# A change to a kernel

A Trainium2 kernel in Tile for eight cores. Each change is traced through the code before it is run; then its result is given, and at the end why.

## The inputs

From the reference program:

~~~python
D_MODEL = 1024
BATCH = 1
SEQ = 256
DEPTH = 2
HEAD_DIM = 64
RWKV_HEADS = (D_MODEL // 2) // HEAD_DIM
FOX_HEADS = (D_MODEL // 2) // HEAD_DIM
RWKV_WIDTH = RWKV_HEADS * HEAD_DIM
FOX_WIDTH = FOX_HEADS * HEAD_DIM
MIX_WIDTH = RWKV_WIDTH + FOX_WIDTH
DECAY_LORA = int(max(32, round(1.8 * RWKV_WIDTH ** 0.5 / 32) * 32))
AAA_LORA = int(max(32, round(1.8 * RWKV_WIDTH ** 0.5 / 32) * 32))
GATE_LORA = int(max(32, round(0.6 * RWKV_WIDTH ** 0.8 / 32) * 32))
RWKV_COLS = 3 * RWKV_WIDTH + DECAY_LORA + AAA_LORA + GATE_LORA
FOX_COLS = 3 * FOX_WIDTH + FOX_HEADS
IN_COLS = RWKV_COLS + FOX_COLS
FOX_BLOCK = 128
CONV_WIDTH = 31
D_FF = 2816
N_EXPERTS = 8
TOP_K = 2
D_FF_EXPERT = 3584
LN_EPS = 1e-5
GN_EPS = 64e-5
DEEPNORM_ALPHA = (2.0 * DEPTH) ** 0.25
DEEPNORM_BETA = (8.0 * DEPTH) ** -0.25
N_EVEN = (DEPTH + 1) // 2
N_ODD = DEPTH // 2
kernel_name = "hybrid_rwkv7_fox_conformer_moe_deepnorm"
~~~

## The kernel

This version passes the check below. Parts that the changes do not touch are left out, as marked.

~~~python
import math
import numpy as np
import concourse.bass as bass
from concourse import mybir
F32 = mybir.dt.float32
BF16 = mybir.dt.bfloat16
F32R = mybir.dt.float32r
U32 = mybir.dt.uint32
ACT = mybir.ActivationFunctionType
ALU = mybir.AluOpType
AX = mybir.AxisListType
ALPHA = 4.0 ** 0.25
LN_EPS = 1e-5
GN_EPS = 64e-5
KAPPA = -math.exp(-0.5)
NB = 7
FFB = 512
def input_shard_spec():
    ax = ("core_a", "core_b", "hbm")
    return {
        "rwkv_w0": (None, ax),
        "rwkv_w_up": (None, None, ax),
        "rwkv_a0": (None, ax),
        "rwkv_a_up": (None, None, ax),
        "rwkv_g_up": (None, None, ax),
        "rwkv_k_k": (None, ax, None),
        "rwkv_k_a": (None, ax, None),
        "rwkv_r_k": (None, ax, None),
        "rwkv_gn_g": (None, ax, None),
        "rwkv_gn_b": (None, ax, None),
        "fox_b_f": (None, ax),
        "ffn_w_gate": (None, None, ax),
        "ffn_w_up": (None, None, ax),
        "ffn_w_down": (None, ax, None),
        "conv_w_dw": (None, None, ax),
        "conv_b_dw": (None, ax),
        "moe_w_gate": (None, ax, None, None),
        "moe_w_up": (None, ax, None, None),
        "moe_w_down": (None, ax, None, None),
    }
def _tables():
    i = np.arange(128)
    s, t = i[:, None], i[None, :]
    up = (s < t)
    upi = (s <= t)
    def within(b):
        return (s // b) == (t // b)
    u16 = up & within(16)
    off = [up & within(2 * b) & ~within(b) for b in (16, 32, 64)]
    ident = np.eye(128)
    masks = [ident, up, upi]
    for m in [u16] + off:
        masks += [m, m.T]
    sel = np.zeros((128, 64))
    for r in range(8):
        for p in range(16):
            for h in range(2):
                sel[16 * r + p, 32 * h + 16 * h + p] = 1.0
    neg = np.where(t > s, -1e30, 0.0)
    ones_up = up.astype(np.float64)
    qe = np.zeros((128, 128))
    for j in range(4):
        qe[j, 32 * j:32 * j + 32] = 1.0
    tb = np.concatenate([m.astype(np.float64) for m in masks] + [sel, neg, ones_up, np.ones((128, 128)), qe], axis=1)
    quarter = np.where((s % 32) == (t % 32), 0.25, 0.0)
    iota = np.tile(np.arange(256)[None, :], (128, 1))
    tf = np.concatenate([ident, np.ones((128, 128)), quarter, iota], axis=1).astype(np.float32)
    return tb, tf
def kernel(tc, ins, outs):
    import ml_dtypes
    nc = tc.nc
    out = outs[0]
    tb_np, tf_np = _tables()
    tb_d = nc.inline_tensor(tb_np.astype(ml_dtypes.bfloat16), name="tabb")
    tf_d = nc.inline_tensor(tf_np, name="tabf")
    NTB = tb_np.shape[1]
    NTF = tf_np.shape[1]
    pid_s = nc.sync.partition_id()
    pid_a = nc.scalar.partition_id()
    pid_g = nc.gpsimd.partition_id()
    I = {k: v for k, v in ins.items()}
    big_cm = tc.sbuf_pool(name="big", bufs=1)
    big = big_cm.__enter__()
    ps_cm = tc.psum_pool(name="ps", bufs=8)
    psp = ps_cm.__enter__()
    cnt = [0]
    def ps(dt=F32):
        cnt[0] += 1
        n = 512 if dt == F32 else 1024
        return psp.tile([128, n], dt, name="ps%d" % cnt[0], tag="ps")
    BLK = 8192
    class Region:
        def __init__(self, base, size):
            self.base, self.size, self.cur = base, size, 0
        def tile(self, shape, dt, name):
            nb = int(np.prod(shape[1:])) * (4 if dt in (F32, U32, F32R) else 2)
            nb = (nb + 31) // 32 * 32
            assert self.cur + nb <= self.size, (name, self.cur, nb, self.size)
            t = big.tile(list(shape), dt, name=name, offset=self.base + self.cur)
            self.cur += nb
            return t
        def reset(self, at=0):
            self.cur = at
    MW = 18 * BLK
    misc = Region(MW, 206 * 1024 - MW)
    regE = Region(5 * BLK, 8 * BLK)
    regC = Region(13 * BLK, 5 * BLK)
    PT = misc.tile
    TB = PT([128, NTB], BF16, "TB")
    TF = PT([128, NTF], F32, "TF")
    o = 0
    mk = {}
    TBO = {}
    for nme in ("ident", "up", "upi", "u16", "u16L", "o16", "o16L", "o32", "o32L", "o64", "o64L"):
        mk[nme] = TB[:, o:o + 128]
        TBO[nme] = o
        o += 128
    sel = [TB[:, o:o + 32], TB[:, o + 32:o + 64]]
    o += 64
    mk["neg"] = TB[:, o:o + 128]
    mk["cup"] = TB[:, o + 128:o + 256]
    onesb = TB[:, o + 256:o + 384]
    qe = TB[0:4, o + 384:o + 512]
    identb = mk["ident"]
    identf, onesf, quarter, iota = TF[:, 0:128], TF[:, 128:256], TF[:, 256:384], TF[:, 384:640]
    X3 = PT([128, 2, 1024], BF16, "X3")
    regZ = Region(misc.base + misc.cur, 28 * 512)
    misc.cur += 28 * 512
    ZT = regZ.tile
    D2 = [None, None]
    D2[1] = PT([128, 2, 1024], BF16, "D2b")
    d1 = [ZT([32, 8, 128], BF16, "d1a"), PT([32, 8, 128], BF16, "d1b")]
    pp = PT([128, 2, 1024], BF16, "pp")
    yall = PT([128, 2, 128], BF16, "yall")
    x_own = ZT([32, 1024], BF16, "x_own")
    lnq = PT([128, 9, 256], BF16, "lnq")
    pcol = PT([128, 60], BF16, "pcol")
# ... lines 138 to 146 left out
    wA = regE.tile([128, 8, 545], BF16, "wA")
    xs = regE.tile([128, 2, 1024], BF16, "xs")
    xT = regE.tile([128, 8, 256], BF16, "xT")
    w_out = regE.tile([128, 8, 1024], BF16, "w_out")
    fg = regE.tile([128, 8, 352], BF16, "fg")
    fu = regE.tile([128, 8, 352], BF16, "fu")
    fd = regE.tile([128, 3, 1024], BF16, "fd")
    X1 = regE.tile([128, 2, 1024], BF16, "X1")
    x1T = regE.tile([128, 8, 256], BF16, "x1T")
    D2[0] = misc.tile([128, 2, 1024], BF16, "D2a")
    RT = regC.tile
# ... lines 158 to 160 left out
    x_d = I["x"]
    win = I["mix_w_in"]
    mu_d = I["rwkv_mu"]
    def col(c, p0, n, src, eng=None, w=1):
        (eng or nc.gpsimd).dma_start(out=pcol[p0:p0 + n, c:c + w], in_=src)
    def colv(src1d):
        return src1d.unsqueeze(1)
    def wseg(dst, src):
        nc.sync.dma_start(out=wA[:, :, dst[0]:dst[1]], in_=src.rearrange("(c p) f -> p c f", p=128))
    iot8 = PT([128, 8], F32, "iot8")
    nc.gpsimd.iota(iot8[:], [[1, 8]], base=0, channel_multiplier=0, allow_small_or_imprecise_dtypes=True)
    mhalf = PT([128, 1], F32, "mhalf")
    nc.vector.memset(pcol[:], 0.0)
    nc.vector.memset(mhalf[:], -0.5)
    onesr = RT([64, 256], F32, "onesr")
    nc.vector.memset(onesr[:], 1.0)
    nc.scalar.dma_start(out=TB[:, 0:128], in_=tb_d[:, 0:128])
    for h in range(2):
        nc.sync.dma_start(out=xs[:, h, :], in_=x_d[0, h * 128:(h + 1) * 128, :])
    wseg((192, 352), win[0, :, 1536:1696])
    wseg((128, 192), win[0, :, bass.ds(pid_s * 64 + 1024, 64)])
    wseg((0, 64), win[0, :, bass.ds(pid_s * 64 + 512, 64)])
    wseg((64, 128), win[0, :, bass.ds(pid_s * 64, 64)])
    col(1, 64, 64, colv(mu_d[0, 1536:1600]))
    col(1, 0, 64, colv(mu_d[0, bass.ds(pid_g * 64 + 1024, 64)]))
    nc.gpsimd.dma_start(out=w_up[64:96, :], in_=I["rwkv_w_up"][0])
    nc.gpsimd.dma_start(out=w_up[96:128, :], in_=I["rwkv_a_up"][0])
    col(0, 0, 64, colv(mu_d[0, bass.ds(pid_g * 64 + 512, 64)]))
    col(0, 64, 64, colv(mu_d[0, bass.ds(pid_g * 64, 64)]))
    col(2, 0, 96, colv(mu_d[0, 1600:1696]))
    nc.gpsimd.dma_start(out=g_up[:], in_=I["rwkv_g_up"][0])
    col(26, 0, 1, colv(I["fox_b_f"][0, :]), nc.scalar)
    nc.scalar.dma_start(out=wA[:, :, 544:545], in_=win[0, :, bass.ds(pid_a + 3232, 1)].rearrange("(c p) f -> p c f", p=128))
    col(3, 0, 64, colv(I["rwkv_w0"][0, :]), nc.scalar)
    col(4, 0, 64, colv(I["rwkv_a0"][0, :]), nc.scalar)
# ... lines 196 to 210 left out
    for h in range(2):
        nc.sync.dma_start(out=x_own[16 * h:16 * h + 16, :], in_=x_d[0, bass.ds(pid_s * 16 + 128 * h, 16), :])
    nc.sync.dma_start(out=fg[:], in_=I["ffn_w_gate"][0].rearrange("(c p) f -> p c f", p=128))
    nc.sync.dma_start(out=fu[:], in_=I["ffn_w_up"][0].rearrange("(c p) f -> p c f", p=128))
    nc.sync.dma_start(out=fd[:, 0:2, :], in_=I["ffn_w_down"][0, 0:256, :].rearrange("(c p) f -> p c f", p=128))
    nc.sync.dma_start(out=fd[0:96, 2, :], in_=I["ffn_w_down"][0, 256:352, :])
    names = ["mix_ln_g", "mix_ln_b", "ffn_ln_g", "ffn_ln_b", "conv_b_pw2", "conv_post_ln_g", "conv_post_ln_b", "moe_ln_g", "moe_ln_b"]
    for n, nm in enumerate(names):
        nc.sync.dma_start(out=lnq[:, n, :], in_=I[nm][0].rearrange("(j f) -> j f", j=4).unsqueeze(1).broadcast_to([4, 32, 256]))
    col2 = PT([128, 60], BF16, "pcol2")
    pc2 = PT([128, 60], F32, "pc2")
    nc.vector.memset(col2[:], 0.0)
    nc.sync.dma_start(out=col2[:, 0:1], in_=colv(I["conv_b_pw1"][0, bass.ds(pid_s * 128, 128)]))
    nc.sync.dma_start(out=col2[:, 1:2], in_=colv(I["conv_b_pw1"][0, bass.ds(pid_s * 128 + 1024, 128)]))
    nc.sync.dma_start(out=col2[:, 2:10], in_=I["conv_ln_g"][0].rearrange("(c p) -> p c", p=128))
    nc.sync.dma_start(out=col2[:, 10:18], in_=I["conv_ln_b"][0].rearrange("(c p) -> p c", p=128))
    nc.sync.dma_start(out=col2[:, 18:49], in_=I["conv_w_dw"][0].rearrange("j c -> c j"))
    bdw = PT([1, 128], BF16, "bdw")
    nc.sync.dma_start(out=bdw[:], in_=I["conv_b_dw"][:, :])
    nc.sync.dma_start(out=wr[:], in_=I["moe_w_router"][0].rearrange("(c p) e -> p c e", p=128))
    eid = PT([128, 1], F32, "eid")
    nc.sync.dma_start(out=eid[:], in_=iot8[:, bass.ds(pid_s, 1)])
    gblk, ublk, dblk = [], [], []
    wgd = I["moe_w_gate"][0, 0].rearrange("(c p) f -> p c f", p=128)
    wud = I["moe_w_up"][0, 0].rearrange("(c p) f -> p c f", p=128)
    wdd = I["moe_w_down"][0, 0].rearrange("(c p) f -> p c f", p=128)
    def gate(d, g):
        if g is not None:
            tc.add_manual_dep(d.ins, g.ins.name, mybir.DependencyInfo(mybir.DependencyClass.Sync, mybir.DependencyReason.DATA), reason="pace")
    def load_blk(i, g=None):
        t = big.tile([128, 8, 512], BF16, name="blk%d" % i, offset=(i % 18) * BLK)
        if i < 14:
            b = i // 2
            src = (wgd if i % 2 == 0 else wud)[:, :, b * FFB:(b + 1) * FFB]
            (gblk if i % 2 == 0 else ublk).append(t)
            gate(nc.sync.dma_start(out=t[:], in_=src), g)
        else:
            b = i - 14
            dblk.append(t)
            gate(nc.sync.dma_start(out=t[:].rearrange("p a b -> p (a b)").rearrange("p (c f) -> p c f", c=4), in_=wdd[:, 4 * b:4 * b + 4, :]), g)
    for i in range(3):
        load_blk(i)
    cc_cm = tc.collective(
        replica_groups=[list(range(8))],
        shared_outs=[d1[0][:], X1[:], D2[0][:], d1[1][:], X3[:], D2[1][:]], sems=8)
    mm = nc.tensor.matmul
    tr = nc.tensor.transpose
    def transpose_x(src, dst, dve=False):
        for hc in range(2):
            for h in range(2):
                pt = ps(BF16)
                for c in range(4):
                    cc_ = hc * 4 + c
                    g_ = tr(pt[:, c * 128:(c + 1) * 128], src[:, h, cc_ * 128:(cc_ + 1) * 128], identb)
                o_ = dst[:, hc * 4:hc * 4 + 4, h * 128:(h + 1) * 128]
                i_ = pt[:, 0:512].rearrange("p (c t) -> p c t", c=4)
                if h == 0 or dve:
                    nc.vector.tensor_copy(o_, i_)
                else:
                    nc.scalar.copy(o_, i_)
        return g_
# ... lines 272 to 275 left out
    transpose_x(xs, xT, dve=True)
    def proj(c0, n, pout, po=0):
        for c in range(8):
            mm(pout[po:po + n, 0:256], wA[:, c, c0:c0 + n], xT[:, c, :], start=(c == 0), stop=(c == 7))
# ... lines 280 to 284 left out
    nc.vector.tensor_scalar(hw[0:64, 3:4], pc[0:64, 6:7], -0.5, 1.0, ALU.mult, ALU.add)
    def shift(pg, n, ci, dst):
        nc.scalar.activation(dst[0:n, :], pg[0:n, 0:256], ACT.Identity, scale=omu[0:n, ci:ci + 1])
        return nc.vector.scalar_tensor_tensor(dst[0:n, 1:256], pg[0:n, 0:255], pc[0:n, ci:ci + 1], dst[0:n, 1:256], ALU.mult, ALU.add)
# ... lines 289 to 329 left out
    KH = KAPPA * 0.5
# ... lines 331 to 367 left out
    KR = RT([64, 2, 2, 128], F32R, "KR")
    def c2(ap):
        return ap.rearrange("p (c t) -> p c t", c=2)
    Bn = RT([64, 256], F32R, "Bn")
# ... lines 372 to 382 left out
    for i in range(2):
        mm(pM[i][:, 128:256], KR[:, i, 0, :], Bn[:, ch[i]], start=True, stop=True)
        mm(pM[i][:, 0:128], Bn[:, ch[i]], KR[:, i, 0, :], start=True, stop=True)
    def two(ap):
        return ap.rearrange("p (a t) -> p a t", a=2)
    ML = [[None] * 4 for _ in range(2)]
    LO = [[None] * 3 for _ in range(2)]
# ... lines 390 to 395 left out
    PP = [[RT3([128, 2, 128], F32R, "PP%d_%d" % (i, l)) for l in range(2)] for i in range(2)]
    WV = [ML[0][0], ML[1][0]]
# ... lines 398 to 405 left out
    for i in range(2):
        nc.gpsimd.tensor_tensor(PP[i][0][:], ML[i][0][:], identf.unsqueeze(1).broadcast_to([128, 2, 128]), ALU.add)
    def ev(i, o_, i_):
        if i == 0:
            nc.vector.tensor_copy(o_, i_)
        else:
            nc.scalar.copy(o_, i_)
    cur = [0, 0]
    def diag2(p):
        return p[:].rearrange("p (a t) -> p a t", a=4)[:, 0:4:3, :]
    def addP(i, lA, rA, lB, rB, last=False):
        pq = ps()
        old, new = PP[i][cur[i]], PP[i][1 - cur[i]]
# ... lines 419 to 426 left out
        src = pq[:, 0:128] if last else diag2(pq)
        d = new[:, 0, :] if last else new[:]
        o_ = old[:, 0, :] if last else old[:]
# ... lines 430 to 434 left out
    def upd(i, ml):
        old = PP[i][cur[i]]
        addP(i, ml[:, 1, :], fl(old[:]), old[:, 0, :], fl(ml[:]))
    def sqr(i, lv):
        o_ = ML[i][lv]
        pm = ps()
        mm(pm[:, 0:256], o_[:, 1, :], fl(o_[:]), start=True, stop=True)
        mm(pm[:, 256:512], o_[:, 0, :], fl(o_[:]), start=True, stop=True)
        ev(i, ML[i][lv + 1][:], diag2(pm))
    def mW(i, l):
        old = PP[i][cur[i]]
        pm = ps()
        mm(pm[:, 0:256], LO[i][l][:, 1, :], fl(old[:]), start=True, stop=True)
        mm(pm[:, 256:512], LO[i][l][:, 0, :], fl(old[:]), start=True, stop=True)
        ev(i, WV[i][:], diag2(pm))
    def mP(i, l):
        old = PP[i][cur[i]]
        addP(i, old[:, 1, :], fl(WV[i][:]), old[:, 0, :], fl(WV[i][:]), last=(l == 2))
    fxs = [None, None]
    def fox1(h):
# ... lines 455 to 463 left out
        Pe = regE.tile([128, 256], BF16, "Pe%d" % h)
# ... lines 465 to 467 left out
    def fox2(h):
        n, fs, Pe = fxs[h]
        pT = ps(BF16)
        for kb in range(h + 1):
            tr(pT[:, 128 * kb:128 * kb + 128], Pe[:, 128 * kb:128 * kb + 128], identb)
        PeT = regE.tile([128, 256], BF16, "PeT%d" % h)
        nc.vector.tensor_copy(PeT[:, 0:n], pT[:, 0:n])
        fxs[h] = (n, fs, PeT)
    def fox3(h):
        n, fs, PeT = fxs[h]
        pO = ps()
        for kb in range(h + 1):
            mm(pO[:, 0:64], PeT[:, 128 * kb:128 * kb + 128], vf[:, kb, :], start=(kb == 0), stop=(kb == h))
        nc.vector.tensor_scalar(yall[:, h, 64:128], pO[:, 0:64], fs[:, 2:3], None, ALU.mult)
    msch = tc.manual_schedule(engines={mybir.EngineType.PE})
# ... lines 483 to 516 left out
    VBK = RT3([128, 4, 64], F32R, "VBK")
# ... lines 518 to 549 left out
    U = RT3([128, 2, 64], F32R, "U")
# ... lines 551 to 585 left out
        py = ps()
# ... lines 587 to 593 left out
        pw_i = nc.gpsimd.tensor_tensor(st6[:, i, 7:8], st6[:, i, 7:8], mhalf[:], ALU.pow)
# ... lines 595 to 598 left out
    S_ = cc.sems
    def exchange(k, dst, src, **kw):
        inc = cc.remote_dma_broadcast_einops(dst, src, remote_sem=S_[k], **kw)
        cc.wait_inc(S_[k], inc, acquire=[dst])
# ... lines 603 to 607 left out
    row_g = [None]
    def row_to_T(src, name):
        pt = ps(BF16)
        for c in range(8):
            row_g[0] = tr(pt[:, 32 * c:32 * c + 32], src[:, 128 * c:128 * c + 128] if len(src.shape) == 2 else src[:, c, :], identb[0:32, 0:32])
        return pt
    def dense_q(lT, w):
        pz = ps()
        for j in range(4):
            for c in range(8):
                mm(pz[32 * j:32 * j + 32, 0:256], lT[:, 32 * c:32 * c + 32], w[:, c, 256 * j:256 * j + 256],
                   start=(c == 0), stop=(c == 7), tile_position=(0, 32 * j))
        return pz
    def ln_q(pz, gi, bi):
        nc.vector.tensor_tensor(zq[:], pz[:, 0:256], resid[:], ALU.add)
        nc.vector.bn_stats(sm[:, 0:6], zq[:])
        nc.vector.bn_aggr(sm[:, 6:8], sm[:, 0:6])
        nc.vector.scalar_tensor_tensor(sm[:, 7:8], sm[:, 6:7], sm[:, 6:7], sm[:, 7:8], ALU.mult, ALU.add)
        pst = ps()
        mm(pst[:, 0:2], quarter, sm[:, 6:8], start=True, stop=True)
        nc.vector.tensor_copy(sm[:, 8:10], pst[:, 0:2])
        nc.vector.tensor_tensor(sm[:, 10:11], sm[:, 8:9], sm[:, 8:9], ALU.mult)
        nc.vector.tensor_scalar(sm[:, 11:12], sm[:, 9:10], sm[:, 10:11], LN_EPS, ALU.subtract, ALU.add)
        nc.gpsimd.tensor_tensor(sm[:, 12:13], sm[:, 11:12], mhalf[:], ALU.pow)
        nc.vector.tensor_scalar(zq2[:], zq[:], sm[:, 8:9], sm[:, 12:13], ALU.subtract, ALU.mult)
        nc.vector.tensor_tensor(zq2[:], zq2[:], lnq[:, gi, :], ALU.mult)
        nc.vector.tensor_tensor(xq[:], zq2[:], lnq[:, bi, :], ALU.add)
    def to_rows():
        for half in range(2):
            pw_ = ps()
            for j2 in range(2):
                j = half * 2 + j2
                mm(pw_[0:32, 256 * j2:256 * j2 + 256], identb[:, 32 * j:32 * j + 32], xq[:], start=True, stop=True)
            if half == 0:
                nc.vector.tensor_copy(own32[:, 0:512], pw_[0:32, :])
            else:
                nc.scalar.copy(own32[:, 512:1024], pw_[0:32, :])
    def next_resid(bias=None):
        if bias is None:
            nc.scalar.mul(resid[:], xq[:], ALPHA)
        else:
            nc.vector.scalar_tensor_tensor(resid[:], xq[:], ALPHA, lnq[:, bias, :], ALU.mult, ALU.add)
    aT = PT([128, 256], BF16, "aT")
    pt = row_to_T(d1[0], "y")
    regC.reset()
    pw1 = RT([128, 8, 256], BF16, "pw1")
    X2 = RT([128, 2, 1024], BF16, "X2")
    x2T = RT([128, 8, 256], BF16, "x2T")
    diag = RT([128, 31, 128], BF16, "diag")
    hp = RT([128, 288], BF16, "hp")
    hc = RT([128, 2, 128], BF16, "hc")
    cn = RT([32, 1024], BF16, "cn")
    pw2 = RT([128, 8, 1024], BF16, "pw2")
    w1 = I["conv_w_pw1"]
    for a in range(2):
        gate(nc.sync.dma_start(out=pw1[:, :, 128 * a:128 * a + 128], in_=w1[0, :, bass.ds(pid_s * 128 + 1024 * a, 128)].rearrange("(c p) f -> p c f", p=128)), row_g[0])
    gate(nc.sync.dma_start(out=pw2[:], in_=I["conv_w_pw2"][0].rearrange("(c p) f -> p c f", p=128)), row_g[0])
    with tc.issue_after(pw_i.ins):
        nc.gpsimd.tensor_copy(pc2[:], col2[:])
        for j in range(31):
            nc.gpsimd.tensor_scalar(diag[:, j, :], identb, pc2[:, 18 + j:19 + j], None, ALU.mult)
    nc.vector.tensor_copy(aT[:], pt[:, 0:256])
    pz = dense_q(aT, w_out)
    ln_q(pz, 0, 1)
    to_rows()
    exchange(1, X1[:], own32[:], repeat="R (h p) f -> S (R p) h f", sizes={"h": 2})
    next_resid()
    g1_ = transpose_x(X1, x1T)
    for i in (3, 4, 5):
        load_blk(i, g1_)
    hT = regE.tile([128, 3, 256], BF16, "hTf")
    sg = regE.tile([128, 2, 256], F32, "sgf")
    fw = (128, 128, 96)
    for t in range(3):
        pgu = ps()
        n = fw[t]
        for a, w in enumerate((fg, fu)):
            for c in range(8):
                mm(pgu[0:n, 256 * a:256 * a + 256], w[:, c, 128 * t:128 * t + n], x1T[:, c, :], start=(c == 0), stop=(c == 7))
        nc.scalar.activation(sg[0:n, t % 2], pgu[0:n, 0:256], ACT.Silu)
        nc.vector.tensor_tensor(hT[0:n, t, :], sg[0:n, t % 2], pgu[0:n, 256:512], ALU.mult)
    for h in range(2):
# ... lines 690 to 699 left out
    def sum_q(D):
        pz = ps()
        for j in range(4):
            for h in range(2):
                row_g[0] = mm(pz[32 * j:32 * j + 32, 0:256], sel[h], D[:, h, 256 * j:256 * j + 256], start=(h == 0), stop=(h == 1), tile_position=(0, 32 * j))
        return pz
# ... lines 706 to 713 left out
    S_ = [None] * 3 + list(cc.sems)
# ... lines 715 to 741 left out
    nc.vector.bn_aggr(sm[0:32, 28:30], sm[0:32, 16:28])
    nc.vector.tensor_scalar(sm[0:32, 29:30], sm[0:32, 29:30], LN_EPS, None, ALU.add)
    nc.gpsimd.tensor_tensor(sm[0:32, 30:31], sm[0:32, 29:30], mhalf[0:32, :], ALU.pow)
    nc.vector.tensor_scalar(cn[:], dd, sm[0:32, 28:29], sm[0:32, 30:31], ALU.subtract, ALU.mult)
    pt = row_to_T(cn, "cn")
    for i in (12, 13, 14):
        load_blk(i, row_g[0])
    aT2 = PT([128, 256], BF16, "aT2")
    for c in range(8):
        nc.scalar.activation(aT2[:, 32 * c:32 * c + 32], pt[:, 32 * c:32 * c + 32], ACT.Silu, scale=pc2[:, 2 + c:3 + c], bias=pc2[:, 10 + c:11 + c])
    pz = dense_q(aT2, pw2)
    ln_q(pz, 5, 6)
    to_rows()
    exchange(5, X3[:], own32[:], repeat="R (h p) f -> S (R p) h f", sizes={"h": 2})
    next_resid()
    x3T = big.tile([128, 8, 256], BF16, name="x3T", offset=misc.base + misc.cur)
    misc.cur += 4096
    g5_ = transpose_x(X3, x3T)
    for i in range(15, 21):
        load_blk(i, g5_ if i < 18 else None)
    plg = ps()
    for h in range(2):
        for c in range(8):
            mm(plg[:, 8 * h:8 * h + 8], x3T[:, c, 128 * h:128 * h + 128], wr[:, c, :], start=(c == 0), stop=(c == 7))
    rt = PT([128, 2, 32], F32, "rt")
    ri = PT([128, 2, 8], U32, "ri")
    gm = PT([128, 2, 2], F32, "gm")
    for h in range(2):
        nc.vector.tensor_copy(rt[:, h, 0:8], plg[:, 8 * h:8 * h + 8])
        nc.vector.max(rt[:, h, 8:16], rt[:, h, 0:8])
        nc.vector.max_index(ri[:, h], rt[:, h, 8:16], rt[:, h, 0:8])
    for h in range(2):
        nc.vector.tensor_copy(rt[:, h, 16:18], ri[:, h, 0:2])
        nc.vector.tensor_scalar(rt[:, h, 18:20], rt[:, h, 16:18], eid[:, 0:1], None, ALU.is_equal)
        nc.vector.tensor_tensor(rt[:, h, 20:21], rt[:, h, 8:9], rt[:, h, 9:10], ALU.subtract)
        nc.scalar.activation(rt[:, h, 21:22], rt[:, h, 20:21], ACT.Tanh, scale=0.5)
        nc.vector.tensor_scalar(rt[:, h, 22:23], rt[:, h, 21:22], 0.5, 0.5, ALU.mult, ALU.add)
        nc.vector.tensor_scalar(rt[:, h, 23:24], rt[:, h, 21:22], -0.5, 0.5, ALU.mult, ALU.add)
        nc.vector.tensor_tensor(rt[:, h, 24:26], rt[:, h, 22:24], rt[:, h, 18:20], ALU.mult)
        nc.vector.tensor_tensor(gm[:, h, 0:1], rt[:, h, 18:19], rt[:, h, 19:20], ALU.add)
        nc.vector.tensor_tensor(gm[:, h, 1:2], rt[:, h, 24:25], rt[:, h, 25:26], ALU.add)
    gmb = PT([128, 2], BF16, "gmb")
    nc.vector.tensor_copy(gmb[:], gm[:, :, 0])
    ppos = ps()
    mm(ppos[:, 0:1], mk["cup"], gmb[:, 0:1], start=True, stop=True)
    mm(ppos[:, 1:2], mk["cup"], gmb[:, 1:2], start=True, stop=False)
    mm(ppos[:, 1:2], onesb, gmb[:, 0:1], start=False, stop=True)
    pos = PT([128, 2], F32, "pos")
    nc.vector.tensor_copy(pos[:], ppos[:, 0:2])
    pct = ps()
    mm(pct[0:1, 0:1], gmb[:, 0:1], onesb[:, 0:1], start=True, stop=False)
    mm(pct[0:1, 0:1], gmb[:, 1:2], onesb[:, 0:1], start=False, stop=True)
    cnti = PT([1, 1], mybir.dt.int32, "cnti")
    nc.vector.tensor_scalar(cnti[:], pct[0:1, 0:1], 1.0, None, ALU.max)
    SR = {}
    for e in (nc.tensor, nc.vector, nc.scalar):
        nreg = e.value_load(cnti[0:1, 0:1], min_val=1, max_val=256)
        SR[e] = e.shape_register(0)
        e.move_shape([SR[e]], [[(1, nreg)]])
    def dy(e, ap):
        return ap.shape_from_register(SR[e])
    Pd = PT([128, 2, 256], BF16, "Pd")
    Pg = PT([128, 2, 256], BF16, "Pg")
    for h in range(2):
        nc.vector.tensor_scalar(Pd[:, h, :], iota, pos[:, h:h + 1], gm[:, h, 0:1], ALU.is_equal, ALU.mult)
        nc.gpsimd.tensor_scalar(Pg[:, h, :], Pd[:, h, :], gm[:, h, 1:2], None, ALU.mult)
    xg = x3T
    for c in range(8):
        pgx = ps()
        for h in range(2):
            mm(dy(nc.tensor, pgx[:, 0:256]), X3[:, h, 128 * c:128 * c + 128], dy(nc.tensor, Pd[:, h, :]), start=(h == 0), stop=(h == 1))
        if c % 2 == 0:
            nc.vector.tensor_copy(dy(nc.vector, xg[:, c, :]), dy(nc.vector, pgx[:, 0:256]))
        else:
            nc.scalar.activation(dy(nc.scalar, xg[:, c, :]), dy(nc.scalar, pgx[:, 0:256]), ACT.Copy)
    PgT = PT([128, 2, 2, 128], BF16, "PgT")
    pgt = ps(BF16)
    for sb in range(2):
        for h in range(2):
            tr(pgt[:, (sb * 2 + h) * 128:(sb * 2 + h) * 128 + 128], Pg[:, h, 128 * sb:128 * sb + 128], identb)
    nc.vector.tensor_copy(PgT[:].rearrange("p a b c -> p (a b c)"), pgt[:, 0:512])
    regZ.reset()
    hm = ZT([128, 28, 256], BF16, "hm")
    sg2 = PT([128, 2, 256], BF16, "sg2")
    up2 = PT([128, 2, 256], BF16, "up2")
    nc.gpsimd.memset(sg2[:], 0.0)
    nc.gpsimd.memset(up2[:], 0.0)
    for t in range(28):
        pgu = ps()
        b, o0 = t // 4, (t % 4) * 128
        for a, w in enumerate((gblk[b], ublk[b])):
            for c in range(8):
                mm(dy(nc.tensor, pgu[:, 256 * a:256 * a + 256]), w[:, c, o0:o0 + 128], dy(nc.tensor, xg[:, c, :]), start=(c == 0), stop=(c == 7))
        nc.scalar.activation(dy(nc.scalar, sg2[:, t % 2]), dy(nc.scalar, pgu[:, 0:256]), ACT.Silu)
        nc.vector.tensor_copy(dy(nc.vector, up2[:, t % 2]), dy(nc.vector, pgu[:, 256:512]))
        nc.vector.tensor_tensor(hm[:, t, :], sg2[:, t % 2], up2[:, t % 2], ALU.mult)
    yT = PT([128, 8, 256], BF16, "yT") if False else x3T
    ysl = D2[0]
    ptr_ = [ps(BF16), ps(BF16)]
    yTt = [PT([128, 256], BF16, "yTt0"), PT([128, 256], BF16, "yTt1")]
    for y_ in yTt:
        nc.gpsimd.memset(y_[:], 0.0)
    for dd_ in range(8):
        py = ps()
        for t in range(28):
            wv = dblk[t // 4][:].rearrange("p a b -> p (a b)").rearrange("p (c f) -> p c f", c=4)
            mm(dy(nc.tensor, py[:, 0:256]), wv[:, t % 4, 128 * dd_:128 * dd_ + 128], dy(nc.tensor, hm[:, t, :]), start=(t == 0), stop=(t == 27))
        nc.vector.tensor_copy(dy(nc.vector, yTt[dd_ % 2][:]), dy(nc.vector, py[:, 0:256]))
        for sb in range(2):
            tr(ptr_[sb][:, 128 * dd_:128 * dd_ + 128], yTt[dd_ % 2][:, 128 * sb:128 * sb + 128], identb)
    ysb = PT([128, 2, 1024], BF16, "ysb") if False else X3
    nc.vector.tensor_copy(ysb[:, 0, :], ptr_[0][:])
    nc.scalar.copy(ysb[:, 1, :], ptr_[1][:])
    for h in range(2):
        for q in range(2):
            pd = ps()
            for sb in range(2):
                mm(pd[:], PgT[:, sb, h, :], ysb[:, sb, 512 * q:512 * q + 512], start=(sb == 0), stop=(sb == 1))
            if q == 0:
                nc.vector.tensor_copy(pp[:, h, 0:512], pd[:])
            else:
                nc.scalar.copy(pp[:, h, 512:1024], pd[:])
    exchange(6, D2[1][:], pp[:], rearrange="R (S p) h f -> S (R p) h f")
    pz = sum_q(D2[1])
    ln_q(pz, 7, 8)
    to_rows()
    exchange(7, D2[0][:], own32[:], repeat="R (h p) f -> S (R p) h f", sizes={"h": 2})
    nc.sync.dma_start(out=out[0].rearrange("(h q) f -> q h f", h=2), in_=D2[0][:])
    cc_cm.__exit__(None, None, None)
    ps_cm.__exit__(None, None, None)
    big_cm.__exit__(None, None, None)
~~~

## The check

Each version is built for the chip and then run in the instruction-level simulator with its race detector on. The run must end, and the outputs must be finite and agree with the reference within bounds. A version can fail by a data race, a semaphore race, a deadlock, NaN or inf, wrong values, a read of memory that it has not written, or a refusal by the build. The simulator fills memory that was never written with NaN and refuses most reads of bytes that still belong to an earlier tile. Tile gives a tile its slot at its first write; tiles of one tag take their slots in the order in which the code first writes them, while other ready work may be reordered; a deadlock over slots is found when the kernel is built. The race detector takes semaphore waits and drains, with what follows from them, as order. Queue order serves between TensorE's matmuls and transposes, except in the row-tile case below; on another engine it does not order a compute instruction's write after an earlier compute instruction's read, whatever the distance. It also counts as data races, when nothing orders them, two engines on one PSUM bank and 32-partition quadrant, reads included; two matmuls from different row tiles of one tiling mode into one bank and quadrant; and two Pool instructions in which different Q7 cores both read or both write the same 16 partitions, the cores being counted from each operand's start partition. A wait on an engine's compute instruction covers its earlier compute instructions. Most reads of SBUF or PSUM bytes last written under another tensor's name are refused, padding included.

## Change 1, to the kernel above

~~~diff
--- before.py
+++ after.py
@@ -34,9 +34,9 @@
         "ffn_w_down": (None, ax, None),
         "conv_w_dw": (None, None, ax),
         "conv_b_dw": (None, ax),
-        "moe_w_gate": (None, ax, None, None),
-        "moe_w_up": (None, ax, None, None),
-        "moe_w_down": (None, ax, None, None),
+        "moe_w_gate": (None, None, None, ax),
+        "moe_w_up": (None, None, None, ax),
+        "moe_w_down": (None, None, ax, None),
     }
 def _tables():
     i = np.arange(128)
@@ -63,8 +63,7 @@
         qe[j, 32 * j:32 * j + 32] = 1.0
     tb = np.concatenate([m.astype(np.float64) for m in masks] + [sel, neg, ones_up, np.ones((128, 128)), qe], axis=1)
     quarter = np.where((s % 32) == (t % 32), 0.25, 0.0)
-    iota = np.tile(np.arange(256)[None, :], (128, 1))
-    tf = np.concatenate([ident, np.ones((128, 128)), quarter, iota], axis=1).astype(np.float32)
+    tf = np.concatenate([ident, np.ones((128, 128)), quarter], axis=1).astype(np.float32)
     return tb, tf
 def kernel(tc, ins, outs):
     import ml_dtypes
@@ -122,7 +121,7 @@
     onesb = TB[:, o + 256:o + 384]
     qe = TB[0:4, o + 384:o + 512]
     identb = mk["ident"]
-    identf, onesf, quarter, iota = TF[:, 0:128], TF[:, 128:256], TF[:, 256:384], TF[:, 384:640]
+    identf, onesf, quarter = TF[:, 0:128], TF[:, 128:256], TF[:, 256:384]
     X3 = PT([128, 2, 1024], BF16, "X3")
     regZ = Region(misc.base + misc.cur, 28 * 512)
     misc.cur += 28 * 512
@@ -170,6 +169,8 @@
     iot8 = PT([128, 8], F32, "iot8")
     nc.gpsimd.iota(iot8[:], [[1, 8]], base=0, channel_multiplier=0, allow_small_or_imprecise_dtypes=True)
     mhalf = PT([128, 1], F32, "mhalf")
+    iotab = PT([128, 256], BF16, "iotab")
+    nc.gpsimd.iota(iotab[:], [[1, 256]], base=0, channel_multiplier=0, allow_small_or_imprecise_dtypes=True)
     nc.vector.memset(pcol[:], 0.0)
     nc.vector.memset(mhalf[:], -0.5)
     onesr = RT([64, 256], F32, "onesr")
@@ -228,26 +229,27 @@
     bdw = PT([1, 128], BF16, "bdw")
     nc.sync.dma_start(out=bdw[:], in_=I["conv_b_dw"][:, :])
     nc.sync.dma_start(out=wr[:], in_=I["moe_w_router"][0].rearrange("(c p) e -> p c e", p=128))
-    eid = PT([128, 1], F32, "eid")
-    nc.sync.dma_start(out=eid[:], in_=iot8[:, bass.ds(pid_s, 1)])
-    gblk, ublk, dblk = [], [], []
-    wgd = I["moe_w_gate"][0, 0].rearrange("(c p) f -> p c f", p=128)
-    wud = I["moe_w_up"][0, 0].rearrange("(c p) f -> p c f", p=128)
-    wdd = I["moe_w_down"][0, 0].rearrange("(c p) f -> p c f", p=128)
     def gate(d, g):
         if g is not None:
             tc.add_manual_dep(d.ins, g.ins.name, mybir.DependencyInfo(mybir.DependencyClass.Sync, mybir.DependencyReason.DATA), reason="pace")
+    blk = {}
+    NSL = 15
     def load_blk(i, g=None):
-        t = big.tile([128, 8, 512], BF16, name="blk%d" % i, offset=(i % 18) * BLK)
-        if i < 14:
-            b = i // 2
-            src = (wgd if i % 2 == 0 else wud)[:, :, b * FFB:(b + 1) * FFB]
-            (gblk if i % 2 == 0 else ublk).append(t)
-            gate(nc.sync.dma_start(out=t[:], in_=src), g)
+        e, k = i // 3, i % 3
+        off = (i % NSL) * BLK
+        if k < 2:
+            if k == 0:
+                t = big.tile([128, 8, 896], BF16, name="blk%d" % i, offset=off)
+            else:
+                t = blk[i - 1]
+            src = I["moe_w_gate" if k == 0 else "moe_w_up"][0, e].rearrange("(c p) f -> p c f", p=128)
+            gate(nc.sync.dma_start(out=t[:, :, 448 * k:448 * k + 448], in_=src), g)
         else:
-            b = i - 14
-            dblk.append(t)
-            gate(nc.sync.dma_start(out=t[:].rearrange("p a b -> p (a b)").rearrange("p (c f) -> p c f", c=4), in_=wdd[:, 4 * b:4 * b + 4, :]), g)
+            t = big.tile([128, 4, 1024], BF16, name="blk%d" % i, offset=off)
+            wd_ = I["moe_w_down"][0, e]
+            gate(nc.sync.dma_start(out=t[:, 0:3, :], in_=wd_[64:448, :].rearrange("(c p) f -> p c f", p=128)), g)
+            gate(nc.sync.dma_start(out=t[:, 3, :], in_=wd_[0:128, :]), g)
+        blk[i] = t
     for i in range(3):
         load_blk(i)
     cc_cm = tc.collective(
@@ -653,19 +655,18 @@
     pw1 = RT([128, 8, 256], BF16, "pw1")
     X2 = RT([128, 2, 1024], BF16, "X2")
     x2T = RT([128, 8, 256], BF16, "x2T")
-    diag = RT([128, 31, 128], BF16, "diag")
     hp = RT([128, 288], BF16, "hp")
     hc = RT([128, 2, 128], BF16, "hc")
+    diag = RT([128, 31, 128], BF16, "diag")
     cn = RT([32, 1024], BF16, "cn")
     pw2 = RT([128, 8, 1024], BF16, "pw2")
     w1 = I["conv_w_pw1"]
     for a in range(2):
         gate(nc.sync.dma_start(out=pw1[:, :, 128 * a:128 * a + 128], in_=w1[0, :, bass.ds(pid_s * 128 + 1024 * a, 128)].rearrange("(c p) f -> p c f", p=128)), row_g[0])
     gate(nc.sync.dma_start(out=pw2[:], in_=I["conv_w_pw2"][0].rearrange("(c p) f -> p c f", p=128)), row_g[0])
-    with tc.issue_after(pw_i.ins):
-        nc.gpsimd.tensor_copy(pc2[:], col2[:])
-        for j in range(31):
-            nc.gpsimd.tensor_scalar(diag[:, j, :], identb, pc2[:, 18 + j:19 + j], None, ALU.mult)
+    nc.vector.tensor_copy(pc2[:], col2[:])
+    for j in range(31):
+        nc.scalar.activation(diag[:, j, :], identb, ACT.Copy, scale=pc2[:, 18 + j:19 + j])
     nc.vector.tensor_copy(aT[:], pt[:, 0:256])
     pz = dense_q(aT, w_out)
     ln_q(pz, 0, 1)
@@ -757,110 +758,189 @@
     x3T = big.tile([128, 8, 256], BF16, name="x3T", offset=misc.base + misc.cur)
     misc.cur += 4096
     g5_ = transpose_x(X3, x3T)
-    for i in range(15, 21):
-        load_blk(i, g5_ if i < 18 else None)
     plg = ps()
     for h in range(2):
         for c in range(8):
             mm(plg[:, 8 * h:8 * h + 8], x3T[:, c, 128 * h:128 * h + 128], wr[:, c, :], start=(c == 0), stop=(c == 7))
+    regS = Region(15 * BLK, 3 * BLK)
     rt = PT([128, 2, 32], F32, "rt")
     ri = PT([128, 2, 8], U32, "ri")
-    gm = PT([128, 2, 2], F32, "gm")
+    me = PT([128, 2, 4, 8], F32, "me")
     for h in range(2):
         nc.vector.tensor_copy(rt[:, h, 0:8], plg[:, 8 * h:8 * h + 8])
         nc.vector.max(rt[:, h, 8:16], rt[:, h, 0:8])
         nc.vector.max_index(ri[:, h], rt[:, h, 8:16], rt[:, h, 0:8])
-    for h in range(2):
-        nc.vector.tensor_copy(rt[:, h, 16:18], ri[:, h, 0:2])
-        nc.vector.tensor_scalar(rt[:, h, 18:20], rt[:, h, 16:18], eid[:, 0:1], None, ALU.is_equal)
-        nc.vector.tensor_tensor(rt[:, h, 20:21], rt[:, h, 8:9], rt[:, h, 9:10], ALU.subtract)
-        nc.scalar.activation(rt[:, h, 21:22], rt[:, h, 20:21], ACT.Tanh, scale=0.5)
-        nc.vector.tensor_scalar(rt[:, h, 22:23], rt[:, h, 21:22], 0.5, 0.5, ALU.mult, ALU.add)
-        nc.vector.tensor_scalar(rt[:, h, 23:24], rt[:, h, 21:22], -0.5, 0.5, ALU.mult, ALU.add)
-        nc.vector.tensor_tensor(rt[:, h, 24:26], rt[:, h, 22:24], rt[:, h, 18:20], ALU.mult)
-        nc.vector.tensor_tensor(gm[:, h, 0:1], rt[:, h, 18:19], rt[:, h, 19:20], ALU.add)
-        nc.vector.tensor_tensor(gm[:, h, 1:2], rt[:, h, 24:25], rt[:, h, 25:26], ALU.add)
-    gmb = PT([128, 2], BF16, "gmb")
-    nc.vector.tensor_copy(gmb[:], gm[:, :, 0])
+    nc.vector.tensor_copy(rt[:, :, 16:18], ri[:, :, 0:2])
+    for h in range(2):
+        for k in range(2):
+            nc.vector.tensor_scalar(me[:, h, k, :], iot8[:], rt[:, h, 16 + k:17 + k], None, ALU.is_equal)
+    mb16 = PT([128, 2, 8], BF16, "mb16")
+    nc.vector.tensor_tensor(me[:, :, 2, :], me[:, :, 0, :], me[:, :, 1, :], ALU.add)
+    nc.vector.tensor_copy(mb16[:], me[:, :, 2, :])
     ppos = ps()
-    mm(ppos[:, 0:1], mk["cup"], gmb[:, 0:1], start=True, stop=True)
-    mm(ppos[:, 1:2], mk["cup"], gmb[:, 1:2], start=True, stop=False)
-    mm(ppos[:, 1:2], onesb, gmb[:, 0:1], start=False, stop=True)
-    pos = PT([128, 2], F32, "pos")
-    nc.vector.tensor_copy(pos[:], ppos[:, 0:2])
+    mm(ppos[:, 0:8], mk["cup"], mb16[:, 0, :], start=True, stop=True)
+    mm(ppos[:, 8:16], mk["cup"], mb16[:, 1, :], start=True, stop=False)
+    mm(ppos[:, 8:16], onesb, mb16[:, 0, :], start=False, stop=True)
     pct = ps()
-    mm(pct[0:1, 0:1], gmb[:, 0:1], onesb[:, 0:1], start=True, stop=False)
-    mm(pct[0:1, 0:1], gmb[:, 1:2], onesb[:, 0:1], start=False, stop=True)
-    cnti = PT([1, 1], mybir.dt.int32, "cnti")
-    nc.vector.tensor_scalar(cnti[:], pct[0:1, 0:1], 1.0, None, ALU.max)
+    for h in range(2):
+        mm(pct[0:1, 0:8], onesb[:, 0:1], mb16[:, h, :], start=(h == 0), stop=(h == 1))
+    cnti = PT([1, 2, 8], mybir.dt.int32, "cnti")
+    cntf = PT([1, 8], F32, "cntf")
+    nc.vector.tensor_scalar(cnti[:, 0, :], pct[0:1, 0:8], 1.0, None, ALU.max)
+    nc.vector.tensor_scalar(cntf[:], pct[0:1, 0:8], 128.5, 511.0, ALU.is_gt, ALU.mult)
+    nc.vector.tensor_scalar(cnti[:, 1, :], cntf[:], 1.0, None, ALU.add)
+    posm = PT([128, 2, 8], F32, "posm")
+    nc.vector.scalar_tensor_tensor(posm[:], ppos[:, 0:16].rearrange("p (h e) -> p h e", h=2), 1.0, me[:, :, 2, :], ALU.add, ALU.mult)
+    nc.vector.tensor_scalar(posm[:], posm[:], -1.0, None, ALU.add)
+    nc.vector.tensor_tensor(rt[:, :, 20:21], rt[:, :, 8:9], rt[:, :, 9:10], ALU.subtract)
+    nc.scalar.activation(rt[:, :, 21:22], rt[:, :, 20:21], ACT.Tanh, scale=0.5)
+    nc.vector.tensor_scalar(rt[:, :, 22:23], rt[:, :, 21:22], 0.5, 0.5, ALU.mult, ALU.add)
+    nc.vector.tensor_scalar(rt[:, :, 23:24], rt[:, :, 21:22], -0.5, 0.5, ALU.mult, ALU.add)
+    for h in range(2):
+        nc.vector.tensor_scalar(me[:, h, 3, :], me[:, h, 0, :], rt[:, h, 22:23], None, ALU.mult)
+        nc.vector.scalar_tensor_tensor(me[:, h, 3, :], me[:, h, 1, :], rt[:, h, 23:24], me[:, h, 3, :], ALU.mult, ALU.add)
+    ghl = PT([128, 2, 8, 2], BF16, "ghl")
+    nc.vector.tensor_copy(ghl[:, :, :, 0], me[:, :, 3, :])
+    nc.vector.tensor_tensor(ghl[:, :, :, 1], me[:, :, 3, :], ghl[:, :, :, 0], ALU.subtract)
     SR = {}
-    for e in (nc.tensor, nc.vector, nc.scalar):
-        nreg = e.value_load(cnti[0:1, 0:1], min_val=1, max_val=256)
-        SR[e] = e.shape_register(0)
-        e.move_shape([SR[e]], [[(1, nreg)]])
-    def dy(e, ap):
-        return ap.shape_from_register(SR[e])
-    Pd = PT([128, 2, 256], BF16, "Pd")
-    Pg = PT([128, 2, 256], BF16, "Pg")
-    for h in range(2):
-        nc.vector.tensor_scalar(Pd[:, h, :], iota, pos[:, h:h + 1], gm[:, h, 0:1], ALU.is_equal, ALU.mult)
-        nc.gpsimd.tensor_scalar(Pg[:, h, :], Pd[:, h, :], gm[:, h, 1:2], None, ALU.mult)
-    xg = x3T
-    for c in range(8):
-        pgx = ps()
+    ci = cnti[:].rearrange("p a e -> p (a e)")
+    for e, et in ((nc.tensor, mybir.EngineType.PE), (nc.vector, mybir.EngineType.DVE), (nc.scalar, mybir.EngineType.Activation)):
+        _, vals = nc.values_load_multi_w_load_instructions(ci, [et], min_val=1, max_val=512, skip_runtime_bounds_check_because="counts are clamped to at least 1 and cannot exceed the 256 tokens; widths are 1 or 512")
+        for x in range(8):
+            rs = [e.shape_register(4 * x + q) for q in range(3)]
+            e.move_shape(rs, [[(1, vals[x])], [(1, vals[8 + x])], [(1, vals[x]), (256, 2)]])
+            SR[e, x] = rs
+    def dy(e, x, ap, k=0):
+        return ap.shape_from_register(SR[e, x][k])
+    Pd = regS.tile([128, 8, 2, 256], BF16, "Pd")
+    PdT = regS.tile([128, 8, 2, 256], BF16, "PdT")
+    xgs = [regS.tile([128, 8, 256], BF16, "xg%d" % q) for q in range(2)]
+    regZ.reset()
+    hms = [ZT([128, 4, 256], BF16, "hm%d" % q) for q in range(2)]
+    sgs = ZT([128, 4, 256], BF16, "sg2")
+    ups = ZT([128, 4, 256], BF16, "up2")
+    gsl = ZT([128, 16], F32, "gsl")
+    ysb = [None] * 8
+    ysb[0] = D2[0]
+    ysb[1] = ZT([128, 2, 1024], BF16, "y1")
+    ysb[2] = x3T[:].rearrange("p a b -> p (a b)").rearrange("p (a b) -> p a b", a=2)
+    nc.gpsimd.memset(sgs[:], 0.0)
+    nc.gpsimd.memset(ups[:], 0.0)
+    for q in range(2):
+        nc.gpsimd.memset(hms[q][64:128, 3, :], 0.0)
+    def disp_mask(x):
         for h in range(2):
-            mm(dy(nc.tensor, pgx[:, 0:256]), X3[:, h, 128 * c:128 * c + 128], dy(nc.tensor, Pd[:, h, :]), start=(h == 0), stop=(h == 1))
-        if c % 2 == 0:
-            nc.vector.tensor_copy(dy(nc.vector, xg[:, c, :]), dy(nc.vector, pgx[:, 0:256]))
-        else:
-            nc.scalar.activation(dy(nc.scalar, xg[:, c, :]), dy(nc.scalar, pgx[:, 0:256]), ACT.Copy)
-    PgT = PT([128, 2, 2, 128], BF16, "PgT")
-    pgt = ps(BF16)
-    for sb in range(2):
-        for h in range(2):
-            tr(pgt[:, (sb * 2 + h) * 128:(sb * 2 + h) * 128 + 128], Pg[:, h, 128 * sb:128 * sb + 128], identb)
-    nc.vector.tensor_copy(PgT[:].rearrange("p a b c -> p (a b c)"), pgt[:, 0:512])
-    regZ.reset()
-    hm = ZT([128, 28, 256], BF16, "hm")
-    sg2 = PT([128, 2, 256], BF16, "sg2")
-    up2 = PT([128, 2, 256], BF16, "up2")
-    nc.gpsimd.memset(sg2[:], 0.0)
-    nc.gpsimd.memset(up2[:], 0.0)
-    for t in range(28):
-        pgu = ps()
-        b, o0 = t // 4, (t % 4) * 128
-        for a, w in enumerate((gblk[b], ublk[b])):
+            nc.vector.tensor_scalar(Pd[:, x, h, :], iotab[:], posm[:, h, x:x + 1], None, ALU.is_equal)
+    def disp_T(x):
+        pt = ps(BF16)
+        for sb in range(2):
+            for h in range(2):
+                tr(pt[:, (sb * 2 + h) * 128:(sb * 2 + h) * 128 + 128], Pd[:, x, h, 128 * sb:128 * sb + 128], identb)
+        nc.scalar.copy(PdT[:, x].rearrange("p a b -> p (a b)"), pt[:, 0:512])
+        pgl = ps()
+        for sb in range(2):
+            for h in range(2):
+                mm(pgl[:, 2 * sb:2 * sb + 2], Pd[:, x, h, 128 * sb:128 * sb + 128], ghl[:, h, x, :], start=(h == 0), stop=(h == 1))
+        pv_ = pgl[:, 0:4].rearrange("p (a b) -> p a b", a=2)
+        nc.vector.reduce_sum(gsl[:, 2 * x:2 * x + 2], pv_, axis=AX.X)
+    def disp(x):
+        xg = xgs[x % 2]
+        for cp in range(4):
+            pgx = ps()
+            for k in range(2):
+                c = 2 * cp + k
+                for h in range(2):
+                    mm(dy(nc.tensor, x, pgx[:, 256 * k:256 * k + 256]), X3[:, h, 128 * c:128 * c + 128], dy(nc.tensor, x, Pd[:, x, h, :]), start=(h == 0), stop=(h == 1))
+            o_, i_ = xg[:, 2 * cp:2 * cp + 2, :], two(pgx[:])
+            if cp % 2 == 0:
+                nc.vector.tensor_copy(dy(nc.vector, x, o_, 2), dy(nc.vector, x, i_, 2))
+            else:
+                nc.scalar.activation(dy(nc.scalar, x, o_, 2), dy(nc.scalar, x, i_, 2), ACT.Copy)
+    def gup(x):
+        xg, hm = xgs[x % 2], hms[x % 2]
+        gu = blk[3 * x]
+        def tile_(po, w):
             for c in range(8):
-                mm(dy(nc.tensor, pgu[:, 256 * a:256 * a + 256]), w[:, c, o0:o0 + 128], dy(nc.tensor, xg[:, c, :]), start=(c == 0), stop=(c == 7))
-        nc.scalar.activation(dy(nc.scalar, sg2[:, t % 2]), dy(nc.scalar, pgu[:, 0:256]), ACT.Silu)
-        nc.vector.tensor_copy(dy(nc.vector, up2[:, t % 2]), dy(nc.vector, pgu[:, 256:512]))
-        nc.vector.tensor_tensor(hm[:, t, :], sg2[:, t % 2], up2[:, t % 2], ALU.mult)
-    yT = PT([128, 8, 256], BF16, "yT") if False else x3T
-    ysl = D2[0]
-    ptr_ = [ps(BF16), ps(BF16)]
-    yTt = [PT([128, 256], BF16, "yTt0"), PT([128, 256], BF16, "yTt1")]
-    for y_ in yTt:
-        nc.gpsimd.memset(y_[:], 0.0)
-    for dd_ in range(8):
-        py = ps()
-        for t in range(28):
-            wv = dblk[t // 4][:].rearrange("p a b -> p (a b)").rearrange("p (c f) -> p c f", c=4)
-            mm(dy(nc.tensor, py[:, 0:256]), wv[:, t % 4, 128 * dd_:128 * dd_ + 128], dy(nc.tensor, hm[:, t, :]), start=(t == 0), stop=(t == 27))
-        nc.vector.tensor_copy(dy(nc.vector, yTt[dd_ % 2][:]), dy(nc.vector, py[:, 0:256]))
+                mm(dy(nc.tensor, x, po), w(c), dy(nc.tensor, x, xg[:, c, :]), start=(c == 0), stop=(c == 7))
+        def silu(o_, i_, k=0):
+            nc.scalar.activation(dy(nc.scalar, x, o_, k), dy(nc.scalar, x, i_, k), ACT.Silu)
+        def win(k):
+            return lambda c: gu[:, c, 128 * k:128 * k + 128]
+        bA, bB, bC, bD = ps(), ps(), ps(), ps()
+        for k in range(2):
+            tile_(bA[:, 256 * k:256 * k + 256], win(k))
+        A, B = two(bA[:]), two(bB[:])
+        silu(sgs[0:64, 0:2, :], A[64:128], 2)
+        silu(sgs[64:128, 0, :], A[0:64, 1])
+        silu(sgs[0:64, 3, :], A[0:64, 0])
+        for k in range(2):
+            tile_(bB[:, 256 * k:256 * k + 256], win(2 + k))
+        silu(sgs[64:128, 1:3, :], B[0:64], 2)
+        silu(sgs[0:64, 2, :], B[64:128, 0])
+        nc.vector.tensor_copy(dy(nc.vector, x, ups[0:64, 3, :]), dy(nc.vector, x, B[64:128, 1]))
+        for k in range(2):
+            tile_(bC[:, 256 * k:256 * k + 256], win(4 + k))
+        nc.vector.tensor_copy(dy(nc.vector, x, ups[:, 0:2, :], 2), dy(nc.vector, x, two(bC[:]), 2))
+        nc.vector.tensor_tensor(hm[:, 0:2, :], sgs[:, 0:2, :], ups[:, 0:2, :], ALU.mult)
+        tile_(bD[:, 0:256], win(6))
+        nc.vector.tensor_copy(dy(nc.vector, x, ups[:, 2, :]), dy(nc.vector, x, bD[:, 0:256]))
+        nc.vector.tensor_tensor(hm[:, 2, :], sgs[:, 2, :], ups[:, 2, :], ALU.mult)
+        nc.vector.tensor_tensor(hm[0:64, 3, :], sgs[0:64, 3, :], ups[0:64, 3, :], ALU.mult)
+    def down(x):
+        hm, wd = hms[x % 2], blk[3 * x + 2]
+        if ysb[x] is None:
+            ysb[x] = big.tile([128, 2, 1024], BF16, name="y%d" % x, offset=9 * BLK + (x - 3) * 4096)
         for sb in range(2):
-            tr(ptr_[sb][:, 128 * dd_:128 * dd_ + 128], yTt[dd_ % 2][:, 128 * sb:128 * sb + 128], identb)
-    ysb = PT([128, 2, 1024], BF16, "ysb") if False else X3
-    nc.vector.tensor_copy(ysb[:, 0, :], ptr_[0][:])
-    nc.scalar.copy(ysb[:, 1, :], ptr_[1][:])
+            for q in range(2):
+                pd = ps()
+                for k in range(4):
+                    n = 128
+                    l_, r_, o_ = hm[0:n, k, 128 * sb:128 * sb + 128], wd[0:n, k, 512 * q:512 * q + 512], pd[:]
+                    if sb == 1:
+                        r_, o_ = dy(nc.tensor, x, r_, 1), dy(nc.tensor, x, o_, 1)
+                    mm(o_, l_, r_, start=(k == 0), stop=(k == 3))
+                yo, yi, sc = ysb[x][:, sb, 512 * q:512 * q + 512], pd[:], gsl[:, 2 * x + sb:2 * x + sb + 1]
+                if q == 0:
+                    if sb == 1:
+                        yo, yi = dy(nc.vector, x, yo, 1), dy(nc.vector, x, yi, 1)
+                    nc.vector.tensor_scalar(yo, yi, sc, None, ALU.mult)
+                else:
+                    if sb == 1:
+                        yo, yi = dy(nc.scalar, x, yo, 1), dy(nc.scalar, x, yi, 1)
+                    nc.scalar.activation(yo, yi, ACT.Copy, scale=sc)
+    msch = tc.manual_schedule(engines={mybir.EngineType.PE})
+    msch.__enter__()
+    disp_mask(0)
+    disp(0)
+    disp_mask(1)
+    disp_T(0)
+    for x in range(8):
+        if x < 7:
+            disp(x + 1)
+            if x < 6:
+                disp_mask(x + 2)
+            disp_T(x + 1)
+        gup(x)
+        if x > 0:
+            down(x - 1)
+            if x - 1 < 3:
+                for i in range(3):
+                    load_blk(15 + 3 * (x - 1) + i)
+    down(7)
+    order = [(0, 0)] + [(x, 1) for x in range(8)] + [(x, 0) for x in range(1, 8)]
     for h in range(2):
         for q in range(2):
             pd = ps()
-            for sb in range(2):
-                mm(pd[:], PgT[:, sb, h, :], ysb[:, sb, 512 * q:512 * q + 512], start=(sb == 0), stop=(sb == 1))
+            for n_, (x, sb) in enumerate(order):
+                r_, o_ = ysb[x][:, sb, 512 * q:512 * q + 512], pd[:]
+                if sb == 1:
+                    r_, o_ = dy(nc.tensor, x, r_, 1), dy(nc.tensor, x, o_, 1)
+                mm(o_, PdT[:, x, sb, 128 * h:128 * h + 128], r_, start=(n_ == 0), stop=(n_ == 15), skip_group_check=True)
             if q == 0:
                 nc.vector.tensor_copy(pp[:, h, 0:512], pd[:])
             else:
                 nc.scalar.copy(pp[:, h, 512:1024], pd[:])
+    msch.__exit__(None, None, None)
     exchange(6, D2[1][:], pp[:], rearrange="R (S p) h f -> S (R p) h f")
     pz = sum_q(D2[1])
     ln_q(pz, 7, 8)
~~~

### Trace

1. Hunks in order.
- Shard spec: gate/up split on their last axis (3584/8 = 448), down on its row axis (448 rows).
- `_tables`: the f32 `iota` goes, so `TF` is 384 wide. `iotab` (BF16, 512 B) is added, written by a Pool `iota`.
- `load_blk`: `eid` and the block lists go. `NSL = 15`; a `[128, 8, 896]` tile per expert, plus a `[128, 4, 1024]` down tile.
- `regC`: `diag` moves behind `hp` and `hc`. `pc2` moves to VectorE and the `diag` build to ScalarE; `issue_after` goes.
- Routing: all experts are routed on each core. `me`, `mb16`, `posm`, `ghl`, `cnti` `[1, 2, 8]` and shape registers `4*x + q` are new.
- Expert loop: `regS`, a new `regZ` layout, `ysb[0..7]`, PE in manual order, PSUM tag `ps` (8 slots).

2. Sharding. Each core holds 448 hidden units of all 8 experts, so its `pp` is a partial sum over the hidden axis. `exchange(6, ...)` scatters the parts and `sum_q(D2[1])` adds them over cores. The router gate is a per-token scale, linear in the partial. The maths holds.

3. Slots. For i < 15, `i % 15` equals the old `i % 18`, so the start addresses are unchanged. A gate/up tile takes 8·896·2 = 14336 B, inside two 8192 B slots. Expert 0: slots 0–1 and 2. Expert 2: 6–7 and 8. Expert 4: 12–13 and 14. `blk[i - 1]` exists whenever k = 1, because the printed groups start at multiples of 3 (0, 3, 12). The calls for 6..11 are left out. i = 15, 18, 21 return to slots 0, 3, 6 after `down(0)`, `down(1)`, `down(2)`. They are traced before `gup(5)`, `gup(6)`, `gup(7)` need them. Tile's dependencies cover the WAR on the old blocks.

4. `regC` offsets. `pw1` 4096 + `X2` 4096 + `x2T` 4096 + `hp` 576 + `hc` 512 + `diag` 7936 = 21312; `cn` gives 23360 and `pw2` 39744, against 40960. It fits. Does `blk14` overwrite a live `diag`? Its load is gated on `row_g[0]`, the transposes of `cn`, which follow the convolution.

5. `diag` on ScalarE: `Copy` of `identb` with `scale=pc2[:, 18 + j:19 + j]`, a per-partition f32 scale. The Trainium skill lists a pointer scale as an ACTIVATE operand. `pc2` is filled from `col2`, which is memset and then loaded. It closes.

6. `regS`: `Pd` 8·2·256·2 = 8192, `PdT` 8192, two `xgs` of 4096: 24576 = 3·8192 exactly. Blocks no longer use slots 15–17. The former tenants (`diag`, `cn`, `pw2`) have their last reads before exchange 5. `regZ`: 4096 + 2048 + 2048 + 64 + 4096 = 12352 ≤ 14336. In `misc`, the dropped masks and `TF` columns exceed the additions.

7. Hidden unit map. Windows 0–2 are gate 0–383, window 3 is gate 384–447 then up 0–63, and windows 4–6 are up 64–447. `sgs[0:64, 0:2]` from `A[64:128]` takes gates 64–127 and 192–255. `sgs[64:128, 0]` takes 128–191. `sgs[64:128, 1:3]` from `B[0:64]` takes 256–319 and 384–447. `sgs[0:64, 2]` takes 320–383, and `sgs[0:64, 3]` takes 0–63. `ups` 0, 1, 2 are up 64–191, 192–319, 320–447, and `ups[0:64, 3]` is 0–63 from `B[64:128, 1]`. The down tile holds rows 64–447 in chunks 0–2 and rows 0–127 in chunk 3. Rows 64–127 of chunk 3 meet `hms[q][64:128, 3, :]`, which is zero. Every unit counts once.

8. Positions. `(ppos + 1) * me - 1` gives -1 for an unrouted token and the rank otherwise. `iotab` 0..255 is exact in BF16. `ppos[:, 8:16]` adds the first half's count with `onesb`. Its `start=True` clears bits of the finished first group only. The counts use `onesb[:, 0:1]` as lhsT and give `[1, 8]`.

9. Widths. Register 1 is 1 or 512: `is_gt` 128.5 times 511, plus 1. With at most 128 tokens, slots 128–255 of `Pd` are zero, so `PdT` at sb = 1 is zero. Is the one column read there finite and written? `down` writes columns 0 and 512 of `ysb[x][:, 1]`, exactly those the combine reads. `hm` past n comes from `sgs`/`ups`, memset first and later finite. `xgs` is not memset, but `disp` writes n columns per chunk through register 2 (`(1, n), (256, 2)`) and `gup` reads the same n. No unwritten byte is read.

10. Combine. `(0, 0)` starts at full 512 width, so every column's bits are set; the narrow sb = 1 matmuls add; `(7, 0)` stops. `PdT[:, x, sb, 128h:]` matches `pt` block `sb*2+h`. `ghl` splits the gate into high and low BF16, and the `reduce_sum` over `pv_` restores it in f32.

11. `ysb` storage. y3..y7 start at 9·8192 + (x-3)·4096. y3–y6 lie in slots 9–10, whose last reader is `gup(3)`, before `down(3)`. y7 starts at slot 11, whose last reader is `down(3)`. `x3T` is last read by the router matmuls, before `down(2)`. `D2[0]` is a remote target again in exchange 7. A peer sends that only after it holds this core's `pp`, which follows the combine's read of `ysb[0]`. Closed.

12. PSUM and deadlock. First writes are all PE, in manual order. `disp_T` takes two tiles in turn and `gup` four. Readers need only earlier PE work and the block loads, whose WAR waits on earlier PE work too. The expert loop's matmuls all use K = 128 at row 0, so no two row tiles meet in a bank there.

13. Pool memsets. `ups` starts at partition 0, then `hms[q][64:128, 3, :]` starts at 64. Counting cores from the start, could two cores write partitions 64–79, core 4 for `ups` and core 0 for `hms`? The bytes differ, and no printed line gives the second a wait on the first. If the detector goes by partitions alone, this pair is a race unless Tile's generated semaphores separate it. Tile is described as generating every semaphore; the code shows no explicit one. This stays the one open point.

14. Shape registers and loads. Indices reach 30. `max_val=512` exceeds the 256-wide operands of register 0, but actual counts are at most 256, as the skip reason says. The `TF` load lies in left-out lines, so nothing is concluded from it.

15. Weighing. Mapping, offsets, widths and lifetimes agree with the code. The riskiest new memory access is the narrow sb = 1 read of `ysb`, closed by the same register on write and read (step 9). The Pool pair of step 13 is the main doubt, and a data race would be the likeliest failure. Forecast: the version passes, with that reservation.

Verdict before the run: it passes the check (chance of passing: 64 in 100).

### Result

The version deadlocked.

~~~text
concourse.bass_interp.DeadlockException: Deadlock detected!
Tile blk15_1791 (needed by I-1792, InstDMACopy from kernel.py::246) is waiting for a slot of tag 'offset=0 bytes=14336 bufs=1 align_bytes=32' of pool 'big' (bufs=1); all of that tag's slots are held by blk0_208.
Tile blk17_1794 (needed by I-1795, InstDMACopy from kernel.py::250) is waiting for a slot of tag 'offset=16384 bytes=8192 bufs=1 align_bytes=32' of pool 'big' (bufs=1); all of that tag's slots are held by blk2_211.
Tile blk18_1930 (needed by I-1931, InstDMACopy from kernel.py::246) is waiting for a slot of tag 'offset=24576 bytes=14336 bufs=1 align_bytes=32' of pool 'big' (bufs=1); all of that tag's slots are held by blk3_802.
Tile blk20_1933 (needed by I-1934, InstDMACopy from kernel.py::250) is waiting for a slot of tag 'offset=40960 bytes=8192 bufs=1 align_bytes=32' of pool 'big' (bufs=1); all of that tag's slots are held by blk5_805.
Tile blk21_2069 (needed by I-2070, InstDMACopy from kernel.py::246) is waiting for a slot of tag 'offset=49152 bytes=14336 bufs=1 align_bytes=32' of pool 'big' (bufs=1); all of that tag's slots are held by blk6_898.
Tile blk23_2072 (needed by I-2073, InstDMACopy from kernel.py::250) is waiting for a slot of tag 'offset=65536 bytes=8192 bufs=1 align_bytes=32' of pool 'big' (bufs=1); all of that tag's slots are held by blk8_951.
Tile cntf_1208 (needed by I-1210, InstTensorScalarPtr from kernel.py::790) is waiting for a slot of tag 'offset=204288 bytes=32 bufs=1 align_bytes=32' of pool 'big' (bufs=1); live tiles on the bytes of that tag's free slots: cnti_1207.
If the tiles on a line above must be live at the same time, raise bufs= for their tag or give some of them another tag.
If tiles on the same bytes must be live at the same time, give one of them other bytes, for example with offset= or a larger ring window.
[cut]
~~~

## Trying a fix

The last printed line that names a tile, before the cut, says that `cntf`, a 32-byte tile at offset 204288, waits for bytes held by the live `cnti`. `Region.tile` counts 4 bytes only for `F32`, `U32` and `F32R`. Change 1 widens `cnti` to `[1, 2, 8]` int32: 16 elements advance the cursor by 32 bytes, while the tile takes 64, so its second half lies on `cntf`. The write of `cnti[:, 1, :]` reads `cntf`, so `cnti` cannot end before `cntf` is written. The counts never reach the shape registers, the experts never run, and `blk15` to `blk23` wait for `blk0` to `blk8`. A repair can reserve 64 bytes for `cnti`. Correcting the element size in `Region.tile` does this for every int32 tile; `cnti` is the only printed one.

~~~diff
--- before.py
+++ after.py
@@ -93,5 +93,5 @@
             self.base, self.size, self.cur = base, size, 0
         def tile(self, shape, dt, name):
-            nb = int(np.prod(shape[1:])) * (4 if dt in (F32, U32, F32R) else 2)
+            nb = int(np.prod(shape[1:])) * (4 if dt in (F32, U32, F32R, mybir.dt.int32) else 2)
             nb = (nb + 31) // 32 * 32
             assert self.cur + nb <= self.size, (name, self.cur, nb, self.size)
~~~

`cntf` moves 32 bytes up, clear of `cnti`, so the counts can be finished and loaded, and the block slots free in order. The `misc` region ends at 210944, far above 204320 plus the few small tiles that follow, so space is no risk. The run had not reached the expert loop: its shape registers, the narrow reads and the Pool memsets that start at different partitions may still hide a second fault. The closed cause outweighs these. Chance of passing: 80 in 100.

The patched version passed the check.

The run confirms that charging int32 four bytes clears the slot deadlock and that no second fault stopped this version; the patched version was not run on a chip. The patch cures the fault and adds no order. It gives up 32 bytes of `misc` and no part of the change. Adding 32 to `misc.cur` right after the allocation of `cnti` would also do, but would leave the size test wrong for the next int32 tile.

## Why change 1 failed

Two tiles placed by offset on common bytes cannot be live together: Tile keeps their first writes in program order, and the later one waits for the last use of the earlier one. A release depends on all of a tile's accessors, which is Tile's own rule. Before the change `cnti` was `[1, 1]`: charged 2 bytes, really 4, and covered by the rounding up to 32.

On a chip. The build stops while the instructions are being ordered, so no program exists and nothing reaches a chip.

The trace in hindsight. No step sized `cnti`. Step 8 followed the counts only as values ("give `[1, 8]`"). Step 6 disposed of `misc` with "the dropped masks and `TF` columns exceed the additions", which tests the total and assumes that neighbouring tiles are disjoint. Step 15's summary that the offsets and lifetimes "agree with the code" was therefore false for `cnti` and `cntf`. The printed `Region.tile` and the new shape were enough to predict the wait.

Step 12, headed "PSUM and deadlock", looked for slot cycles only among PSUM tiles, PE order and block loads; it did not ask about small SBUF tiles placed by `offset=`. Its statement that the readers "need only earlier PE work and the block loads" left out the shape registers, which the readers with `dy(...)` need and which wait for `cnti`.

Step 13 left the Pool memsets of `ups` and `hms[q][64:128, 3, :]` open as a possible race. The patched version keeps those lines and no race was reported, so the main doubt of step 15 was misplaced. The check counts two cores that write the same 16 partitions and names no exception for different bytes, and the printed lines do not show what orders the pair.

To carry over. When a change enlarges a tile placed by a hand-written offset allocator, recompute its bytes with that allocator's own dtype test and compare them with the real size. Rounding can hide a wrong element size until the tile outgrows the padding, and an overlapped neighbour that feeds the same tile then becomes a slot cycle.
